# A change to a kernel

A Trainium2 kernel in raw Bass. Each change is traced through the code before it is run; then its result is given, and at the end why.

## The inputs

From the reference program:

~~~python
D_MODEL = 1024
BATCH = 1
SEQ = 256
DEPTH = 2
HEAD_DIM = 64
N_HEADS_DIFF = 4
N_HEADS_FOX = 4
N_HEADS_SB = 4
N_HEADS_DSA = 4
N_IDX_HEADS = 8
IDX_DIM = 64
TOPK_MAX = 256
ROPE_THETA = 500000.0
ROPE_DIM = HEAD_DIM // 4
Q_BLOCK = 128
D_FF = 2816
N_BRANCH = 4
NORM_EPS = 1e-6
SUBLN_EPS = 1e-5
W_DIFF = N_HEADS_DIFF * 2 * HEAD_DIM
W_FOX = N_HEADS_FOX * HEAD_DIM
W_SB = N_HEADS_SB * HEAD_DIM
W_DSA = N_HEADS_DSA * HEAD_DIM
IN_SPLITS = (
    W_DIFF, W_DIFF, W_DIFF,
    W_FOX, W_FOX, W_FOX, N_HEADS_FOX,
    W_SB, W_SB, W_SB,
    W_DSA, W_DSA, W_DSA, N_IDX_HEADS * IDX_DIM, IDX_DIM, N_IDX_HEADS,
)
IN_WIDTH = sum(IN_SPLITS)
DEPTH_2 = 1
CTX_LEN = 256
GRID_W = 64
H_A = 4
DK_A = 128
DV_A = 128
C_A = H_A * DV_A
SHORT_CONV = 5
CHUNK = 64
H_B = 8
N_B = 64
C_B = H_B * N_B
LORA_W = 64
LORA_A = 64
LORA_G = 128
A_COLS = 4 * C_A + 4 * H_A
B_COLS = 3 * C_B + 2 * LORA_W + 2 * LORA_A + LORA_G
IN_COLS = A_COLS + B_COLS + 2 * D_MODEL
N_GROUPS = 4
TOP_K = 2
def setup_inputs(seed=0):
    out = dict(first_inputs(seed))
    for name, value in second_inputs(seed + 1).items():
        if name != "x":
            out[name + "_2"] = value
    return out
def setup_inputs(seed=0):
    import zlib
    import numpy as np
    out = dict(_drawn_inputs(seed))
    spreads = {}
    factors = {'ffn1_norm': 3.379,
     'mix_norm': 2.924,
     'lam_q2': 7.79,
     'lam_k2': 3.192,
     'diff_gain': 5.582,
     'b_gate': 8.0,
     'ffn2_norm': 4.225,
     'ada_b_2': 5.162,
     'norm_mix_g_2': 3.646,
     'gdn_a_log_2': 3.123,
     'gdn_onorm_g_2': 7.61,
     'rwkv_w2_2': 6.528,
     'rwkv_a0_2': 8.0,
     'rwkv_k_k_2': 35.024,
     'rwkv_k_a_2': 4.048,
     'rwkv_lnx_g_2': 64.0,
     'rwkv_lnx_b_2': 64.0,
     'router_grp_b_2': 200.0,
     'router_exp_b_2': 56.832,
     'c_ctx_2': 4.399,
     'norm_ffn_g_2': 8.0,
     'router_grp_2': 4.484,
     'router_exp_2': 4.494,
     'moe_w_gate_2': 4.345,
     'moe_w_up_2': 4.003,
     'moe_w_down_2': 4.021}
    for name, (base, spread) in spreads.items():
        noise = np.random.default_rng([zlib.crc32(name.encode()), seed]).standard_normal(out[name].shape)
        drawn = base * np.exp(spread * noise) if base else spread * noise
        out[name] = __import__('jax').numpy.asarray(drawn.astype(out[name].dtype))
    for name, factor in factors.items():
        out[name] = (out[name] * factor).astype(out[name].dtype)
    return out
~~~

## The kernel

This version passes the check below. Parts that the changes do not touch are left out, as marked.

~~~python
import math
from contextlib import ExitStack
import numpy as np
import concourse.bass as bass
from concourse import mybir
F32 = mybir.dt.float32
F32R = mybir.dt.float32r
I32 = mybir.dt.int32
ALU = mybir.AluOpType
ACT = mybir.ActivationFunctionType
AXX = mybir.AxisListType.X
T = 256
# ... lines 13 to 20 left out
C_ID, C_ONE, C_TRI1, C_NGE, C_NONE = 0, 128, 256, 512, 640
C_CAUS, C_SBM = 768, 1152
C_PAIR = 1536
C_RW = 2048
# ... lines 25 to 29 left out
def constants():
    j = np.arange(128)[:, None]
    t = np.arange(128)[None, :]
    one = np.ones((128, 128))
# ... lines 34 to 42 left out
    same = j // 64 == t // 64
    put(C_RW, -DECAY * same * ((j < t) - 0.5), -DECAY * same * ((j <= t) - 0.5),
# ... lines 45 to 58 left out
SHARED = {name: sem for sem, names in dict(
    pe_once="lam cum ab ab_parts route ranks cw glo wide_c spread shifted own_rows own acc m5_rows", eg="dg", ed="dd", columns="merge mgate out2 conv shift z",
    rw_in="w_in ic_in cums bon_in k_in", gdn_in="re_gate cumg wide_g kk kb_t",
    act_once="lam_exp sine f_log g_log beta group_exp expert_exp spread_root end_root xd_out lnx_root o_root sil w2 low_act",
    rows="k_rows v_rows rv_rows o_rows u_rows back ob b_rows k_rows_r", h_high="d_high yk_high", h_silu="d_silu",
    padded="shift_pad", conv_silu="z_silu", copied_a="out_a x_in_a ctx_a", part_high="m_high y_high",
    gdn_exp="exp_c exp_d exp_g exp_tot", gdn_copy="kb_neg v_out", merge_a="yb mgated", rw_act="w_sig ic exps",
# ... lines 66 to 72 stand in the diff
        self.nc, self.stack, self.known = nc, stack, known
        self.sems, self.n, self.value = {}, {}, {}
    def sem(self, name):
        name = SHARED.get(name, name)
        if name not in self.sems:
            self.sems[name] = self.stack.enter_context(self.nc.semaphore("s_" + name))
        return self.sems[name]
    def did(self, name, *key, by=1):
        count = SHARED.get(name, name)
        self.n[count] = self.n.get(count, 0) + by
        self.value[(name, *key)] = self.n[count]
        return self.sem(name), by
    def at(self, name, *key):
        return self.sem(name), self.known[(name, *key)] if self.known else 1
# ... lines 87 to 90 left out
        self.engine, self.seen = engine, {}
    def wait_ge(self, sem, value):
        if self.seen.get(id(sem), 0) < value:
            self.engine.wait_ge(sem, value)
            self.seen[id(sem)] = value
# ... lines 96 to 110 left out
R_CV, R_MU, R_A0, R_KK, R_KA, R_RK, R_NM, R_NF, R_FG = (128 + r for r in (0, 60, 75, 83, 87, 91, 95, 103, 111))
# ... lines 112 to 127 left out
        for _ in range(n):
# ... lines 129 to 172 left out
def program(nc, A, out, known):
    stack = ExitStack()
    with stack:
        counts = Counts(nc, stack, known)
        did, at, upto = counts.did, counts.at, counts.upto
        PE, DV, AC, PO, SP = (Queue(x) for x in (nc.tensor, nc.vector, nc.scalar, nc.gpsimd, nc.sync))
        V, S, P, M = nc.vector, nc.scalar, nc.gpsimd, nc.tensor
# ... lines 180 to 188 left out
        HB = H[:, 1, :].rearrange("p (k n) -> p k n", k=KD)
# ... lines 190 to 194 left out
        def bank(product, *readers, among=every_bank):
            n = bank_at.get(among, 0)
            b = among[n % len(among)]
            bank_at[among] = n + 1
            for mark in bank_free[b]:
                PE.wait_ge(*at(*mark))
            bank_free[b] = readers
            bank_of[product] = b
            return PS[b]
        def ps_of(*product):
            return PS[bank_of[product]]
# ... lines 206 to 213 left out
        def cst(col, n=128):
            return CST[:, col:col + n]
        ident, ones = cst(C_ID), cst(C_ONE)
        def vec(r):
            return VEC[:, r // 128, r % 128:r % 128 + 1]
        def vec8(r):
            return VEC[:, r // 128, r % 128:r % 128 + 8]
        def mm(o, lhsT, rhs, start, stop):
            return M.matmul(o, lhsT, rhs, start=start, stop=stop, skip_group_check=True)
# ... lines 223 to 333 left out
        def load_ring(upto_job):
            while sent[0] < upto_job:
# ... lines 336 to 343 left out
                for i, (dst, src) in enumerate(fill(slots[slot])):
                    if i and one_by_one_from <= j < one_by_one_to:
                        SP.wait_ge(*at(f"ring{slot}", j, i - 1))
                    nc.sync.dma_start(dst, src).then_inc(*did(f"ring{slot}", j, i, by=16))
# ... lines 348 to 405 left out
        ANG = SM[:, 80:96].rearrange("p (t d) -> p t d", t=2)
        KI = SM[:, 96:112].bitcast(I32).rearrange("p (t d) -> p t d", t=2)
        MOD = SM[:, 956:1052].rearrange("p (c s) -> p c s", s=2)
        SCL = SM[:, 1052:1076].rearrange("p (i c) -> p i c", i=3)
        KF = SM[:, 112:128].rearrange("p (t d) -> p t d", t=2)
        RR = SM[:, 128:144].rearrange("p (t d) -> p t d", t=2)
# ... lines 412 to 445 left out
        def turn(product, readers, src, among=every_bank):
# ... lines 447 to 508 left out
        def angle_dve(part):
# ... lines 510 to 518 left out
            for j, shift in ((part, 0.25 * part),):
# ... lines 520 to 528 left out
                src = ANG
                for cc in (c1, c2, c3):
# ... lines 531 to 533 left out
                    src = RR
# ... lines 535 to 593 left out
        def ffn(f, ws, head, then):
# ... lines 595 to 599 left out
            def tensor():
# ... lines 601 to 618 left out
                for g2 in range(2):
                    bs = [bank(("down", f, 3 * g2 + 2, i // 2, i % 2), ("added", f, 4 * g2 + i)) for i in range(4)]
# ... lines 621 to 761 left out
        def project(l, PQK, VN, TMP, forget, ws, head):
            SPB, FX, FA, FE, _ = forget
# ... lines 764 to 773 left out
            def tensor():
                for gi, (a, bnd) in enumerate(GROUPS):
                    n = bnd - a
                    bs = [bank(("proj", l, gi, 1, t), (("seg_v", "seg_a")[t], l, gi)) for t in range(2)]
# ... lines 778 to 868 left out
        def attend(l, PQK, SG, VN, YT, ST, forget):
# ... lines 870 to 873 left out
            SPB, _, _, _, CQ = forget
# ... lines 875 to 929 left out
            def tensor():
# ... lines 931 to 945 left out
                for kind, h, phase in order:
# ... lines 947 to 1006 left out
                    elif kind in "abcd" and phase == 3:
                        col, ne, rw, _ = v_of(kind, h)
# ... lines 1009 to 1013 left out
            def scalar():
                for i in order_of:
                    if not (i // 2) % 2:
                        AC.wait_ge(*at("turned", l, "qk", i))
                        S.activation(QKT[:, i:i + 2, :].rearrange("p a n -> p (a n)"), ps_of("turned", l, "qk", i), ACT.Copy,
                                     scale=0.125 if src_of[i][2] else 1.0).then_inc(*did("qk_a", l, i))
# ... lines 1020 to 1064 left out
            def vector():
# ... lines 1066 to 1081 left out
                for kind, h, phase in order:
# ... lines 1083 to 1102 left out
                        V.tensor_tensor(Z, Z, ps_of("after", l, h)[:, 0:384], ALU.add).then_inc(*did("stuck_in", l, h))
                    elif kind in "abcd" and phase == 3:
                        _, _, rw, dst = v_of(kind, h)
# ... lines 1106 to 1196 left out
        def branches(l, SG, YT, ws, then):
# ... lines 1198 to 1201 left out
            def tensor():
# ... lines 1203 to 1221 left out
                for c2 in range(4):
                    hi, lo = ws.weights(2 + c2)
                    bs = [bank(("out", l, 2 * c2 + i), ("mixed_in", l, 2 * c2 + i)) for i in range(2)]
# ... lines 1225 to 1338 left out
        def modulate(area, head):
# ... lines 1340 to 1352 left out
            def scalar():
# ... lines 1354 to 1365 left out
                for c in range(KD):
                    AC.wait_ge(*at("unit_x", "n1", c))
                    S.activation(HA[:, c, :], UX[:, c, :], ACT.Identity, bias=MOD[:, c, 0:1],
                                 scale=SCL[:, 0, c:c + 1]).then_inc(*did("u_a", 0, c))
                for c in range(KD):
                    AC.wait_ge(*at("unit_x", "n2", c))
                    S.activation(HB[:, c, :], CS[:, c, :], ACT.Identity, bias=MOD[:, c, 1:2],
                                 scale=SCL[:, 1, c:c + 1]).then_inc(*did("u_a", 1, c))
# ... lines 1374 to 1416 left out
        HALVES = ((slice(0, 64), slice(64, 128)), (slice(64, 128), slice(0, 64)))
# ... lines 1418 to 1534 left out
        def gdn(area):
            QT, KT, KP, VP = area(0, 4, T), area(1024, 4, 2 * T), area(3072, 8, 2, 128), area(5120, 8, 2, 128)
            ZN, OA = area(7168, 4, 256), area(8192, 4, 256)
            PAD = [area(U0 + 520 * i, 520).rearrange("p (s n) -> p s n", s=2) for i in range(3)]
# ... lines 1539 to 1555 left out
            def conv_pe():
                for n in range(13):
# ... lines 1558 to 1578 left out
                    if n < 12:
                        i, j = divmod(n, 4)
                        ns = streams(n)
# ... lines 1582 to 1626 left out
            def conv_act():
                AC.wait_ge(*at("pad_zero", 2))
                for n in range(13):
# ... lines 1630 to 1660 left out
                    if n < 12:
                        ns = streams(n)
# ... lines 1663 to 1678 left out
            def conv_dve():
                for n in range(12):
# ... lines 1681 to 1704 left out
                    if n < 12:
                        i, j = divmod(n, 4)
                        ns = streams(n)
# ... lines 1708 to 1711 left out
                        for tap in range(5):
                            wv = vec(R_CV + 12 * tap + 4 * i + j)
                            src = PAD[n % 3][:, 0:ns, tap:tap + T]
# ... lines 1715 to 1740 left out
            solving, others = (0, 1, 2, 3), (4, 5, 6, 7)
# ... lines 1742 to 1770 left out
            def gates_pe():
                PE.wait_ge(*at("decay"))
                PE.wait_ge(*at("beta"))
                bs = [bank(("re_gate", q), ("g64", q)) for q in range(2)]
# ... lines 1775 to 1805 left out
            def gates_dve():
                dst = G64.rearrange("p i (s o) (e c) -> p e o i s c", o=2, e=2)
                for q in range(2):
                    src = ps_of("re_gate", q)[:, 0:64].rearrange("p (i s o e c) -> p e o i s c", i=2, s=4, o=2, e=2)
# ... lines 1810 to 1821 left out
                V.tensor_tensor(BG, G64[:, 1], EX[:, 0], ALU.mult).then_inc(*did("beta_g"))
# ... lines 1823 to 1859 left out
                V.tensor_scalar(u.E, u.D, 0.0, None, ALU.max).then_inc(*did("d_in", u.n, "e"))
# ... lines 1861 to 1863 left out
                    V.tensor_scalar(u.D, u.D, 0.0, None, ALU.min).then_inc(*did("d_in", u.n, "d"))
# ... lines 1865 to 1873 left out
            def form_pool(u):
# ... lines 1875 to 1877 left out
                PO.wait_ge(*at("g64", 1))
                e4 = u.E.rearrange("p (e c) n -> p e c n", e=2)
                P.tensor_tensor(e4, e4, strict, ALU.mult).then_inc(*did("gdn_pool"))
                PO.wait_ge(*upto("gdn_pool"))
                P.tensor_tensor(u.E, u.E, G64[:, 1, u.n].unsqueeze(2).broadcast_to([128, 4, 64]), ALU.mult).then_inc(
                    *did("masked_e", u.n))
                if u.lat:
                    PO.wait_ge(*at("exp_g", u.n))
                    d4 = u.D.rearrange("p (e c) n -> p e c n", e=2)
                    P.tensor_tensor(d4, d4, cst(C_Q64, 128).rearrange("p (e n) -> p e n", e=2).unsqueeze(2).broadcast_to(
                        [128, 2, 2, 64]), ALU.mult).then_inc(*did("masked_l", u.n))
            def form_dve(u):
                ps = ps_of("kk", u.n)
                DV.wait_ge(*at("kk", u.n))
                DV.wait_ge(*at("masked_e", u.n))
# ... lines 1893 to 1897 left out
                V.scalar_tensor_tensor(out=u.A, in0=ps[:, 0:256].rearrange("p (c n) -> p c n", c=4), scalar=-1.0, in1=u.E,
                                       op0=ALU.mult, op1=ALU.mult).then_inc(*did("neg_a", u.n))
                if u.lat:
                    DV.wait_ge(*at("masked_l", u.n))
                    V.tensor_tensor(u.DT, ps[:, 256:512].rearrange("p (c n) -> p c n", c=4), u.D, ALU.mult).then_inc(
                        *did("qk_dec", u.n))
            def decay_dve(u):
# ... lines 1905 to 1909 left out
                ins.then_inc(*did("q_dec", u.n))
            def scale_pool(u, e):
                if u.n > 3:
                    PO.wait_ge(*at("state", u.n - 4))
                else:
                    for mark in (("unit_k", 7), ("k_rows", 7, 1), ("v_rows", 11, 1), ("beta_g",)):
                        PO.wait_ge(*at(*mark))
# ... lines 1917 to 1922 left out
            def apply_pe(u):
                bs = [bank(("kb_t", u.n, p), ("kb_neg", u.n, p), among=others) for p in range(2)]
# ... lines 1925 to 1929 left out
            def apply_act(u):
# ... lines 1931 to 1933 left out
                for p in range(2):
                    S.activation(u.NKT[:, p], ps_of("kb_t", u.n, p)[:, 0:256].rearrange("p (c n) -> p c n", c=4), ACT.Copy,
                                 scale=-1.0).then_inc(*did("kb_neg", u.n, p))
# ... lines 1937 to 1948 left out
            def new_act(u):
# ... lines 1950 to 1952 left out
                S.activation(u.VNEW, heads4(ps_of("v_new", u.n)), ACT.Copy).then_inc(*did("v_out", u.n))
            def out_pe(u):
                ps = bank(("o", u.n), ("o_sum", u.n), among=others)
                PE.wait_ge(*at("v_out", u.n))
                PE.wait_ge(*at("q_dec", u.n))
# ... lines 1958 to 1973 left out
            def state_pe(u):
                bs = [bank(("state", u.n, p), ("s", u.n), among=others) for p in range(2)]
# ... lines 1976 to 2082 left out
            def tail_act(x):
# ... lines 2084 to 2086 left out
                if x == 6:
                    AC.wait_ge(*at("o_square"))
                    S.activation(SS, SS, ACT.Sqrt, bias=EPS[:, 0:1], scale=1.0 / 128).then_inc(*did("o_root"))
# ... lines 2090 to 2154 left out
                order += [tuple(x) for x in slot if x]
            return order
        def rwkv(area, tail_pe, tail_act, tail_dve):
            OA, OAT = area(8192, 4, 2, 128), area(0, 4, T)
            RT, KT, VP, KKT = area(1024, 4, T), area(2048, 4, 2 * T), area(4096, 8, 4, 64), area(6144, 4, 2 * T)
# ... lines 2160 to 2167 stand in the diff
            SX = [area(15616 + 512 * i, 2, T) for i in (1, 2, 0)]
            VTT, KKS, KKR = (area(x, 2, 512) for x in (17664, 19712, 21760))
            BLK = area(27904, 128)
            EARLY = [area(x, 512) for x in (23808, 24320, 25856, 26368)]
            def rw(v):
# ... lines 2173 to 2175 left out
            def shifted(n):
                i, j = divmod(n, 4)
                return (RT[:, j, :] if i == 0 else KT[:, j, :] if i == 1 else VTT[:, j % 2, :] if i == 2 else
                        (TW, ALO, GLO)[j])
            def shift_pe():
                for n in range(16):
                    tail_pe(n)
                    i, j = divmod(n, 4)
                    if n < 15:
# ... lines 2185 to 2187 left out
                        ns = streams(n)
                        ps = bank(("shift", n), ("shift_pad", n))
                        for k in range(KD):
                            ins = mm(ps[:, 0:T * ns].rearrange("p (s n) -> p s n", s=ns), sv[:, k, 128 * j:128 * j + 128],
                                     uT(k, ns), k == 0, k == KD - 1)
# ... lines 2193 to 2199 left out
                    if n == 9:
                        PE.wait_ge(*at("o_gated"))
                        bs = [bank(("turned", "o", p), ("o_rows", p)) for p in range(2)]
                        for c in range(2):
                            for k in range(4):
                                for p, (own, _) in enumerate(HALVES):
                                    ins = mm(bs[p][:, 256 * c + 64 * k:256 * c + 64 * k + 64], OA[own, k, c, :],
                                             cst(C_I64, 64)[own, :], True, True)
                        ins.then_inc(*did("turned", "o", 1))
                    if 9 <= n < 13:
                        vj = n - 9
                        PE.wait_ge(*at("moved", 8 + vj))
                        ps = bank(("turned", "rv", vj), ("rv_rows", vj))
                        for k in range(8):
                            for own, _ in HALVES:
                                ins = mm(ps[own, 64 * k:64 * k + 64], VTT[own, vj % 2, 64 * k:64 * k + 64],
                                         cst(C_I64, 64)[own, :], True, True)
                        ins.then_inc(*did("turned", "rv", vj))
            def shift_act():
                AC.wait_ge(*at("shift_zero", 2))
                for n in range(15):
                    tail_act(n)
                    i, j = divmod(n, 4)
# ... lines 2223 to 2229 stand in the diff
                        if kj >= 2:
                            AC.wait_ge(*at("unit_kk", kj - 2))
                        S.activation(KKS[:, kj % 2, :], KKT[:, kj, :], ACT.Square).then_inc(*did("squared", "kk", kj))
                    if n == 9:
                        AC.wait_ge(*at("turned", "o", 1))
                        for p in range(2):
                            S.activation(OAT.rearrange("p (c e) n -> p e c n", e=2)[:, p], ps_of("turned", "o", p).rearrange(
                                "p (c n) -> p c n", c=2), ACT.Copy).then_inc(*did("o_rows", p))
                    if 9 <= n < 13:
                        vj = n - 9
                        AC.wait_ge(*at("turned", "rv", vj))
                        S.activation(VP[:, :, vj, :], ps_of("turned", "rv", vj).rearrange("p (k n) -> p k n", k=8),
                                     ACT.Copy).then_inc(*did("rv_rows", vj))
                    if n < 15:
                        pd, ps = PAD[n % 3], ps_of("shift", n)
                        AC.wait_ge(*at("shift", n))
                        if n >= 3:
                            AC.wait_ge(*at("moved", n - 3))
                        ins = S.activation(pd[:, 0, 1:257].rearrange("p (w r) -> p w r", r=4), rw(ps[:, 0:T]), ACT.Copy)
                        if streams(n) == 2:
                            ins = S.activation(pd[:, 1, 1:257], ps[:, T:2 * T], ACT.Copy)
                        ins.then_inc(*did("shift_pad", n))
                    if 6 <= n < 10:
# ... lines 2253 to 2259 stand in the diff
                DV.wait_ge(*upto("v"))
                for i in range(2):
                    ins = V.memset(BLK[64 * i:64 * i + 64, 64 * i:64 * i + 64], 1.0)
                ins.then_inc(*did("blk"))
                for n in range(15):
                    tail_dve(n)
                    i, j = divmod(n, 4)
                    if n == 13:
# ... lines 2268 to 2276 stand in the diff
                        DV.wait_ge(*at("rstd", f"kk{kj}"))
                        V.tensor_tensor(KKT[:, kj, :], KKT[:, kj, :], KKR[:, kj % 2, :], ALU.mult).then_inc(
                            *did("unit_kk", kj))
                    if n < 15:
                        ns = streams(n)
                        pd, sx = PAD[n % 3], SX[n % 3]
                        DV.wait_ge(*at("shift_sum", n))
                        V.scalar_tensor_tensor(out=sx[:, 0:ns, :], in0=sx[:, 0:ns, :], scalar=0.5, in1=pd[:, 0:ns, 1:257],
                                               op0=ALU.mult, op1=ALU.subtract).then_inc(*did("v"))
                        DV.wait_ge(*upto("v"))
                        if i == 2 and j >= 2:
# ... lines 2288 to 2296 stand in the diff
                                *did("kk_in", j))
            def shift_pool():
                PO.wait_ge(*at("v_new", 5))
                PO.wait_ge(*at("o", 5))
                PO.wait_ge(*at("q_dec", 7))
# ... lines 2302 to 2312 stand in the diff
                    if n >= 3:
                        PO.wait_ge(*at("moved", n - 3))
                    P.tensor_tensor(SX[n % 3][:, 0:ns, :], PAD[n % 3][:, 0:ns, 0:256], PAD[n % 3][:, 0:ns, 2:258],
                                    ALU.add).then_inc(*did("shift_sum", n))
                    if n == 13:
                        PO.wait_ge(*upto("low_rank"))
                        PO.wait_ge(*at("shift", 13))
                        P.tensor_copy(G2, EARLY[2]).then_inc(*did("g2"))
# ... lines 2321 to 2324 left out
            SG_, PR, E3, IC = area(U0, 512), area(U0, 4, 128), area(U0 + 512, 4, 128), area(U0 + 1024, 4, 128)
            solving, kept, others = (0, 1, 2, 3), (4,), (5, 6, 7)
# ... lines 2327 to 2330 left out
            for i in range(8):
                u = Unit()
                s, dr = divmod(i, 2)
                u.first, u.last, u.dr, u.t = s == 0, s == 3, dr, token_tile(dr, s)
                u.lat, u.ts = u.t in LAT, slice(128 * u.t, 128 * u.t + 128)
                u.rr = slice(64 * dr, 64 * dr + 64)
# ... lines 2337 to 2363 left out
            def pairs_pe(what, i, x):
# ... lines 2365 to 2380 left out
                        ins = mm(ps[:, 0:T], sv[:, k, 128 * (i % 4):128 * (i % 4) + 128], HA[:, k, :], k == 0, k == KD - 1)
                    if x:
                        ins.then_inc(*did("mgate", 0, i))
                elif what == "gate1":
                    gate1_pe(i, others)
                elif what == "prep" and x == 0:
# ... lines 2387 to 2394 stand in the diff
                    for c in range(4):
                        ins = mm(ps[:, 128 * c:128 * c + 128], A2[u.rr, 128 * c:128 * c + 128], ALO[u.rr, u.ts],
                                 True, True)
# ... lines 2398 to 2409 stand in the diff
                    for q in range(2):
                        for c in range(4):
                            for own, _ in HALVES:
                                ins = mm(ps[own, 4 * q + c:4 * q + c + 1], PR[own, c, 64 * q:64 * q + 64],
                                         ones[own, 0:1], True, True)
                    ins.then_inc(*did("bon_in", i))
                elif what == "rows":
                    pb = bank(("b_in", i), ("b_rows", i), among=others)
                    pk = bank(("k_in", i), ("k_rows_r", i), among=others)
                    PE.wait_ge(*at("bt", i))
                    PE.wait_ge(*at("kt", i))
                    for o in range(2):
                        for c in range(4):
                            at_ = slice(256 * o + 64 * c, 256 * o + 64 * c + 64)
                            for ps, src in ((pb, u.BTT), (pk, u.KTT)):
                                for own, _ in HALVES:
                                    ins = mm(ps[own, at_], src[own, c, u.at64[o]], cst(C_I64, 64)[own, :], True, True)
                                if (o, c) == (1, 3) and src is u.KTT:
                                    ins.then_inc(*did("k_in", i))
                                yield
                elif what == "products":
                    PE.wait_ge(*at("bt", i))
                    PE.wait_ge(*at("kt", i))
                    for b in range(2):
                        ps = bank(("pair", i, x, b), ("masked", i, x, b), among=others)
# ... lines 2435 to 2525 left out
            def scan_act():
                for what, i, x in (piece for together in order for piece in together):
                    u = units[i]
                    if what == "merge0":
# ... lines 2530 to 2532 left out
                        S.activation(YBR[i % 2], ps_of("merge", 0, i)[:, 0:T], ACT.Copy).then_inc(*did("yb", 0, i))
                    elif what == "gate0" and x:
                        AC.wait_ge(*at("mgate", 0, i))
                        if i > 1:
                            AC.wait_ge(*at("weighed_b", 0, i - 2))
                        S.activation(SGB[i % 2], ps_of("mgate", 0, i)[:, 0:T], ACT.Sigmoid).then_inc(*did("mgated", 0, i))
                    elif what == "gate1":
                        gate1_act(i)
# ... lines 2541 to 2547 stand in the diff
                        S.activation(SG_, ps_of("w_in", i), ACT.Sigmoid).then_inc(*did("w_sig", i))
                    elif what == "prep" and x == 1:
                        if i:
                            AC.wait_ge(*at("bt0", i - 1))
                        AC.wait_ge(*at("ic_in", i))
                        for c in range(4):
                            ins = S.activation(IC[:, c, :], ps_of("ic_in", i)[:, 128 * c:128 * c + 128], ACT.Sigmoid,
                                               bias=vec(R_A0 + 4 * u.dr + c))
# ... lines 2556 to 2560 left out
                        for c in range(4):
                            ins = S.activation(u.KTT[:, c, :], IC[:, c, :], ACT.Identity, bias=OMK[:, c:c + 1],
                                               scale=vec(R_KA + c))
                        ins.then_inc(*did("kt0", i))
                        if i == 0:
                            AC.wait_ge(*at("moved", 14))
                            S.activation(GLO, GLO, ACT.Sigmoid).then_inc(*did("low_act", 14))
                    elif what == "prep" and x == 2:
                        if i:
                            AC.wait_ge(*at("kt", i - 1))
# ... lines 2571 to 2580 stand in the diff
                            AC.wait_ge(*at("rw_state", i - 2, 1))
                        AC.wait_ge(*at("k_in", i))
                        S.activation(u.BN, ps_of("b_in", i).rearrange("p (o c n) -> p o c n", o=2, c=4),
                                     ACT.Copy).then_inc(*did("b_rows", i))
                        S.activation(u.KNN, ps_of("k_in", i).rearrange("p (o c n) -> p o c n", o=2, c=4),
                                     ACT.Copy).then_inc(*did("k_rows_r", i))
# ... lines 2587 to 2592 left out
                    elif what == "early":
# ... lines 2594 to 2596 left out
                        S.activation(u.RH[x], ps_of("rh_in", i, x)[:, 0:256].rearrange("p (c n) -> p c n", c=4),
                                     ACT.Copy).then_inc(*did("rh", i, x))
                    elif what == "solved":
# ... lines 2600 to 2602 left out
                        S.activation(u.UU[x], ps_of("uu_in", i, x)[:, 0:256].rearrange("p (c n) -> p c n", c=4),
                                     ACT.Copy).then_inc(*did("uu", i, x))
            def scan_dve():
                for what, i, x in (piece for together in order for piece in together):
                    u = units[i]
                    if what == "prep" and x == 3:
                        DV.wait_ge(*at("exps", i, 1))
                        DV.wait_ge(*at("unit_kk", 3))
                        DV.wait_ge(*at("moved", 14))
                        DV.wait_ge(*at("a2"))
                        if i > 2:
                            DV.wait_ge(*at(*units[i - 3].free))
                        V.tensor_copy(u.E1L, u.ARR.rearrange("p c s (q n) -> p c s q n", q=2)[
                            :, :, 1, :, 63 if u.dr == 0 else 0]).then_inc(*did("e1l", i))
# ... lines 2617 to 2622 left out
                        V.tensor_tensor(u.BTT, u.BTT, E3, ALU.mult).then_inc(*did("bt", i))
                    elif what == "prep" and x == 4:
                        DV.wait_ge(*at("kt0", i))
                        V.tensor_tensor(u.KTT, u.KTT, KT[:, :, u.ts], ALU.mult).then_inc(*did("v"))
# ... lines 2627 to 2632 left out
                    elif what == "prep" and x == 5:
# ... lines 2634 to 2637 left out
                        else:
                            DV.wait_ge(*at("bon", u.other))
                            V.tensor_tensor(b4, b4, p4, ALU.add).then_inc(*did("bon", i))
                    elif what == "prep" and x == 6:
                        V.tensor_tensor(u.KTT, u.KTT, E3, ALU.mult).then_inc(*did("kt", i))
# ... lines 2643 to 2665 left out
                    elif what == "out" and u.lat:
                        y = YA[:, u.k[x], :, :]
                        src = ps_of("rw_out", i, x)[:, 0:256].rearrange("p (c n) -> p c n", c=4)
                        DV.wait_ge(*at("rw_out", i, x))
                        if u.other is None:
                            DV.wait_ge(*at("weighed_b", 0, 7))
                            V.tensor_copy(y, src).then_inc(*did("ya", i, x))
                        else:
                            DV.wait_ge(*at("ya", u.other, 1))
                            V.tensor_tensor(y, y, src, ALU.add).then_inc(*did("ya", i, x))
                    elif what == "state" and not (u.last and x):
                        pv = ps_of("rw_state", i, x)[:, 0:256].rearrange("p (c n) -> p c n", c=4)
# ... lines 2678 to 2680 left out
                        if u.first and x == 0:
                            V.tensor_tensor(u.S, pv, keep, ALU.mult).then_inc(*did("rw_s", i, x))
                        else:
                            DV.wait_ge(*at("rw_s", *before(i, x)))
                            V.tensor_tensor(u.S, u.S, pv, ALU.add).then_inc(*did("v"))
                            DV.wait_ge(*upto("v"))
                            V.tensor_tensor(u.S, u.S, keep, ALU.mult).then_inc(*did("rw_s", i, x))
            def scan_pool():
                for what, i, x in (piece for together in order for piece in together):
                    u = units[i]
                    if what == "weigh":
                        PO.wait_ge(*at("mgated", 0, i))
                        if i > 3:
                            PO.wait_ge(*at("kt", 3))
                        P.tensor_tensor(Y0[i], YBR[i % 2], SGB[i % 2], ALU.mult).then_inc(*did("weighed_b", 0, i))
                    elif what == "prep" and x == 3:
                        PO.wait_ge(*at("unit_kk", 3))
                        if i > 1:
                            PO.wait_ge(*at("k_in", i - 2))
                            PO.wait_ge(*at("pair", i - 2, 1, 1))
                        PO.wait_ge(*at("ic", i))
                        P.tensor_tensor(u.BTT, IC, KKT[:, :, u.ts], ALU.mult).then_inc(*did("bt0", i))
# ... lines 2703 to 2713 left out
        def merge(area, Y0, SG1, gate1_pe, gate1_act):
# ... lines 2715 to 2717 left out
            G2 = HB.rearrange("p k n -> p (k n)")[:, 1024:1536].rearrange("p (c e n) -> p e c n", c=4, e=2)
# ... lines 2719 to 2725 left out
            def tensor():
# ... lines 2727 to 2729 left out
                ins.then_inc(*did("shifted"))
# ... lines 2731 to 2741 left out
                PE.wait_ge(*at("low_act", 14))
                PE.wait_ge(*at("g2"))
# ... lines 2744 to 2778 left out
            def scalar():
                gate1_act(4)
                AC.wait_ge(*at("lnx_square"))
                S.activation(VA, VA, ACT.Sqrt, bias=E64, scale=1.0 / 64).then_inc(*did("lnx_root"))
# ... lines 2783 to 2791 left out
            def vector():
# ... lines 2793 to 2810 left out
                DV.wait_ge(*at("shifted"))
                V.tensor_tensor(RTB, RTB, ps_of("shifted")[:, 0:36], ALU.add).then_inc(*did("rt_bias"))
# ... lines 2813 to 2837 left out
                V.tensor_tensor(own, ps_of("own")[:, 0:128].rearrange("p (a c) -> p a c", c=8),
                                IN_16.unsqueeze(1).broadcast_to([128, 16, 8]), ALU.mult).then_inc(*did("own_out"))
# ... lines 2840 to 2851 left out
            def gpsimd():
                PO.wait_ge(*at("kt", 7))
                PO.wait_ge(*at("bon_in", 7))
                for dst, src in ((LG, A["rwkv_lnx_g_2"][0]), (LB, A["rwkv_lnx_b_2"][0])):
                    for p, (own, _) in enumerate(HALVES):
                        for c in range(4):
                            P.dma_start(dst[own, 64 * c:64 * c + 64], src[128 * c + 64 * p:128 * c + 64 * p + 64].partition_broadcast(
                                64)).then_inc(*did("lnx", by=16))
# ... lines 2860 to 2882 left out
        class Route:
# ... lines 2884 to 2958 left out
            def places_act(self):
                AC.wait_ge(*at("rstd_x"))
                for c in (0, 4):
                    for t in LAT:
                        AC.wait_ge(*at("turned", "u", t, c))
                        S.activation(self.UT[:, t].rearrange("p k q -> p q k")[:, 16 * c:16 * c + 64, :],
                                     ps_of("turned", "u", t, c).rearrange("p (q k) -> p q k", k=KD), ACT.Identity,
                                     scale=self.rs[:, t:t + 1]).then_inc(*did("u_rows", t, c))
# ... lines 2967 to 3090 left out
        def gathered(route):
# ... lines 3092 to 3187 left out
            def scalar():
# ... lines 3189 to 3195 left out
                PV = OWN.rearrange("p (k s) -> p k s", s=2)
# ... lines 3197 to 3278 left out
        def dense(route):
# ... lines 3280 to 3328 left out
            def scalar():
                PV = OWN.rearrange("p (k s) -> p k s", s=2)
                AC.wait_ge(*at("owned"))
                for k in range(KD):
                    AC.wait_ge(*at("xd", k))
                    S.activation(XM[:, k, :], ps_of("xd", k)[:, 0:T], ACT.Identity, bias=PV[:, k, 1:2],
                                 scale=PV[:, k, 0:1]).then_inc(*did("xd_out", k))
# ... lines 3336 to 3366 left out
        class Finish:
# ... lines 3368 to 3387 left out
            def act(self):
# ... lines 3389 to 3400 left out
                for c in (0, 4):
                    AC.wait_ge(*at("turned", st, 0, c))
                    S.activation(self.YO[:, 0, 128 * c:128 * c + 512], ps_of("turned", st, 0, c), ACT.Identity,
                                 scale=self.rs[:, 0:1]).then_inc(*did("out_a", st, 0, c))
# ... lines 3405 to 3478 left out
    for _ in range(2):
# ... lines 3480 to 3486 left out
~~~

## The check

Each version is built for the chip and then run in the instruction-level simulator with its race detector on. The run must end, and the outputs must be finite and agree with the reference within bounds. A version can fail by a data race, a semaphore race, a deadlock, NaN or inf, wrong values, a read of memory that it has not written, or a refusal by the build. The simulator fills memory that was never written with NaN and refuses most reads of bytes that still belong to an earlier tile. The race detector takes semaphore waits and drains, with what follows from them, as order. Queue order serves between TensorE's matmuls and transposes, except in the row-tile case below; on another engine it does not order a compute instruction's write after an earlier compute instruction's read, whatever the distance. It also counts as data races, when nothing orders them, two engines on one PSUM bank and 32-partition quadrant, reads included; two matmuls from different row tiles of one tiling mode into one bank and quadrant; and two Pool instructions in which different Q7 cores both read or both write the same 16 partitions, the cores being counted from each operand's start partition. A wait on an engine's compute instruction covers its earlier compute instructions. Most reads of SBUF or PSUM bytes last written under another tensor's name are refused, padding included.

## Change 1, to the kernel above

~~~diff
--- before.py
+++ after.py
@@ -66,7 +66,7 @@
     dve_once="ab_rows lam_dot lam_diff nlam angle by_row dup f_in soft_f iw cq eps blk decay g_in mod scl o_square o_gated "
              "renorm_sq lnx_square a2 logits group_in expert_in combined rank known chosen picked cw_in cw_out cb_t own_in own_16 own_out owned sums rt_bias rt_w rstd_x grouped",
     copied_v="x_in ctx_v out_v vec", h_low="d_low", h_scaled="c_scaled d_scaled", part_low="m_low y_low", taps="moved",
-    unit_k="unit_kk kk_in", gdn_v="neg_a beta_g cumg_out qk_dec q_dec g64 d_in", pad_zero="shift_zero g2 sil_zero", gdn_mask="masked_e masked_l",
+    unit_k="unit_kk kk_in", gdn_v="neg_a beta_g cumg_out qk_dec q_dec g64 d_in", pad_zero="shift_zero shift_ones low_rank_zero g2 sil_zero", gdn_mask="masked_e masked_l",
     gdn_rows="kb k_dec", inv_0="inv_own", rw_v="bt kt pr bon e1l both yb_v").items() for name in names.split()}
 class Counts:
     def __init__(self, nc, stack, known):
@@ -2160,8 +2160,9 @@
             TW, ALO, GLO, YA = area(8192, 2 * T), area(8704, 2 * T), area(9216, T), area(9472, 4, 4, 64)
             U0 = 11520
             low_rank = HB.rearrange("p k n -> p (k n)")
-            W2, A2, G2 = (low_rank[:, 512 * i:512 * i + 512] for i in range(3))
-            W0 = [low_rank[64 * i:64 * i + 1, 1536:2048] for i in range(2)]
+            A2, G2 = (low_rank[:, 512 * i:512 * i + 512] for i in (1, 2))
+            W2 = [low_rank[:, 1536 * d:1536 * d + 512] for d in range(2)]
+            TWD = [TW, cst(C_NGE, 512)]
             OMK = SM[:, 1244:1248]
             BON = SM[:, 1248:1264].rearrange("p (k c) -> p k c", k=4)
             PAD = [area(10496 + 516 * i, 516).rearrange("p (s n) -> p s n", s=2) for i in (1, 2, 0)]
@@ -2223,7 +2224,7 @@
                     if n == 14:
                         AC.wait_ge(*upto("low_rank"))
                         AC.wait_ge(*at("shift", 13))
-                        S.activation(W2, EARLY[0], ACT.Copy).then_inc(*did("w2"))
+                        S.activation(W2[0], EARLY[0], ACT.Copy).then_inc(*did("w2"))
                     if 5 <= n < 9:
                         kj = n - 5
                         AC.wait_ge(*at("kk_in", kj))
@@ -2253,7 +2254,9 @@
                         root_act(f"kk{n - 6}", 512, 1.0, EPS[:, 0:1], KKR[:, n % 2, :])
                     if n == 12:
                         AC.wait_ge(*at("moved", n))
-                        S.activation(TW, TW, ACT.Tanh).then_inc(*did("low_act", n))
+                        for d, (own, _) in enumerate(HALVES):
+                            ins = S.activation(TWD[d][own], TWD[d][own], ACT.Tanh)
+                        ins.then_inc(*did("low_act", n))
             def shift_dve():
                 V.tensor_scalar(OMK, VEC[:, 1, R_KA - 128:R_KA - 124], -1.0, 1.0, ALU.mult, ALU.add)
                 V.memset(BLK, 0.0).then_inc(*did("v"))
@@ -2268,9 +2271,7 @@
                         DV.wait_ge(*upto("low_rank"))
                         DV.wait_ge(*at("shift", 13))
                         V.tensor_copy(A2, EARLY[1])
-                        for x in range(2):
-                            ins = V.tensor_copy(W0[x], EARLY[3][64 * x:64 * x + 1, :])
-                        ins.then_inc(*did("a2"))
+                        V.tensor_copy(W2[1], EARLY[3]).then_inc(*did("a2"))
                     if 6 <= n < 10:
                         kj = n - 6
                         root_dve(f"kk{kj}", KKR[:, kj % 2, :])
@@ -2288,9 +2289,17 @@
                             DV.wait_ge(*at("turned", "rv", j - 2))
                         if n == 12:
                             DV.wait_ge(*at("turned", "o", 1))
-                        V.scalar_tensor_tensor(out=shifted(n).rearrange("p (s n) -> p s n", s=ns), in0=sx[:, 0:ns, :],
-                                               scalar=vec(R_MU + n), in1=pd[:, 0:ns, 1:257], op0=ALU.mult,
-                                               op1=ALU.add).then_inc(*did("moved", n))
+                            DV.wait_ge(*at("shift_ones"))
+                            V.memset(TWD[0][64:128, :], 1.0)
+                            for d, (own, _) in enumerate(HALVES):
+                                ins = V.scalar_tensor_tensor(out=TWD[d][own].rearrange("p (s n) -> p s n", s=ns),
+                                                             in0=sx[own, 0:ns, :], scalar=vec(R_MU + n)[own], in1=pd[own, 0:ns, 1:257],
+                                                             op0=ALU.mult, op1=ALU.add)
+                            ins.then_inc(*did("moved", n))
+                        else:
+                            V.scalar_tensor_tensor(out=shifted(n).rearrange("p (s n) -> p s n", s=ns), in0=sx[:, 0:ns, :],
+                                                   scalar=vec(R_MU + n), in1=pd[:, 0:ns, 1:257], op0=ALU.mult,
+                                                   op1=ALU.add).then_inc(*did("moved", n))
                         if i == 1:
                             DV.wait_ge(*at("moved", n))
                             V.tensor_scalar(KKT[:, j, :], KT[:, j, :], vec(R_KK + j), None, ALU.mult).then_inc(
@@ -2302,11 +2311,16 @@
                 PO.wait_ge(*at("level_a", "g", 7, 5))
                 for i in range(3):
                     P.memset(PAD[i], 0.0).then_inc(*did("shift_zero", i))
-                for dst, src in ((EARLY[0], A["rwkv_w2_2"][0].rearrange("d r c -> (d r) c")),
-                                 (EARLY[1], A["rwkv_a2_2"][0].rearrange("d r c -> (d r) c")), (EARLY[2], A["rwkv_g2_2"][0]),
-                                 (EARLY[3][0:1, :], A["rwkv_w0_2"][0, 0:1, :]),
-                                 (EARLY[3][64:65, :], A["rwkv_w0_2"][0, 1:2, :])):
+                P.memset(TWD[1], 1.0).then_inc(*did("shift_ones"))
+                for d in range(2):
+                    P.memset(EARLY[3 * d], 0.0).then_inc(*did("low_rank_zero", d))
+                PO.wait_ge(*at("low_rank_zero", 1))
+                for dst, src in ((EARLY[0][0:64, :], A["rwkv_w2_2"][0, 0]), (EARLY[3][64:128, :], A["rwkv_w2_2"][0, 1]),
+                                 (EARLY[1], A["rwkv_a2_2"][0].rearrange("d r c -> (d r) c")), (EARLY[2], A["rwkv_g2_2"][0])):
                     P.dma_start(dst, src).then_inc(*did("low_rank", by=16))
+                for d, (_, other) in enumerate(HALVES):
+                    P.dma_start(EARLY[3 * d][other.start:other.start + 1, :], A["rwkv_w0_2"][0, d:d + 1, :]).then_inc(
+                        *did("low_rank", by=16))
                 for n in range(15):
                     ns = streams(n)
                     PO.wait_ge(*at("shift_pad", n))
@@ -2387,8 +2401,7 @@
                     for mark in (("low_act", 12), ("w2",), ("a2",)):
                         PE.wait_ge(*at(*mark))
                     ps = bank(("w_in", i), ("w_sig", i), among=others)
-                    mm(ps[:, :], TW[u.rr, u.ts], W2[u.rr, :], True, False)
-                    mm(ps[:, :], ones[64 * u.dr:64 * u.dr + 1, :], W0[u.dr], False, True).then_inc(*did("w_in", i))
+                    mm(ps[:, :], TWD[u.dr][:, u.ts], W2[u.dr], True, True).then_inc(*did("w_in", i))
                 elif what == "prep" and x == 1:
                     ps = bank(("ic_in", i), ("ic", i), among=others)
                     PE.wait_ge(*at("moved", 13))
@@ -2398,12 +2411,13 @@
                     ins.then_inc(*did("ic_in", i))
                 elif what == "prep" and x == 2:
                     PE.wait_ge(*at("w_sig", i))
-                    for p in range(2):
-                        ps = bank(("cums", i, p), ("exps", i, p), among=others)
-                        for c in range(2):
-                            ins = mm(ps[:, 256 * c:256 * c + 256], SG_[:, 128 * (2 * p + c):128 * (2 * p + c) + 128],
-                                     cst(C_RW + 256 * u.dr, 256), True, True)
-                        ins.then_inc(*did("cums", i, p))
+                    bs = [bank(("cums", i, p), ("exps", i, p), among=others) for p in range(2)]
+                    for c in range(4):
+                        for p, (own, _) in enumerate(HALVES):
+                            ins = mm(bs[p][:, 128 * c:128 * c + 128].rearrange("p (s n) -> p s n", s=2),
+                                     SG_[own, 128 * c:128 * c + 128],
+                                     cst(C_RW + 256 * u.dr, 256).rearrange("p (s n) -> p s n", s=2)[own, :, own], True, True)
+                    ins.then_inc(*did("cums", i))
                 elif what == "prep" and x == 5:
                     ps = bank(("bon_in", i), ("bon", i), among=others)
                     PE.wait_ge(*at("pr", i))
@@ -2541,7 +2555,7 @@
                     elif what == "prep" and x == 0:
                         AC.wait_ge(*at("moved", 13))
                         if i:
-                            AC.wait_ge(*at("cums", i - 1, 1))
+                            AC.wait_ge(*at("cums", i - 1))
                             if units[i - 1].lat:
                                 AC.wait_ge(*at("bon_in", i - 1))
                         AC.wait_ge(*at("w_in", i))
@@ -2571,10 +2585,10 @@
                         if i > 2:
                             AC.wait_ge(*at(*units[i - 3].free))
                         for p in range(2):
-                            pv = ps_of("cums", i, p).rearrange("p (c s n) -> p c s n", c=2, s=2)
-                            AC.wait_ge(*at("cums", i, p))
-                            S.activation(u.ARR[:, 2 * p:2 * p + 2, :, :], pv, ACT.Exp)
-                            S.activation(E3[:, 2 * p:2 * p + 2, :], pv[:, :, 1, :], ACT.Exp, scale=-1.0).then_inc(
+                            pv, own = ps_of("cums", i, p).rearrange("p (c s n) -> p c s n", c=4, s=2), HALVES[p][0]
+                            AC.wait_ge(*at("cums", i))
+                            S.activation(u.ARR[:, :, :, own], pv, ACT.Exp)
+                            S.activation(E3[:, :, own], pv[:, :, 1, :], ACT.Exp, scale=-1.0).then_inc(
                                 *did("exps", i, p))
                     elif what == "rows":
                         if i > 1:
~~~

### Trace

1. The hunks in order.
 - SHARED: `shift_ones` and `low_rank_zero` join the `pad_zero` semaphore.
 - Views: `W2` becomes two [128,512] views of `low_rank`, at columns 0 and 1536. `W0` goes. `TWD` pairs `TW` with CST columns 512 to 1023.
 - `shift_act`: `W2[0]` copy, and a split Tanh.
 - `shift_dve`: `W2[1]` copied whole from `EARLY[3]`. At n = 12 a wait, a memset and two half-partition instructions.
 - `shift_pool`: one ones-memset, two zero-memsets, a wait, six DMAs instead of five.
 - PE: one K=128 matmul for `w_in`. `cums` is built per 64-row half into two banks, with one increment.
 - ACT: waits on `cums` lose their last key, and the `exps` views are reshaped.

2. Does the augmented product equal the old pair of matmuls? For d = 0, `HALVES[0]` is own 0:64, other 64:128. `EARLY[0]` is zeroed, rows 0:64 get `rwkv_w2_2[0, 0]`, and row `other.start` = 64 gets `w0[0]`. `TWD[0]` holds tanh data in rows 0:64 and 1.0 in rows 64:128. The sum is tanh·w2 + 1·w0 + 63 terms of 1·0. For d = 1, `EARLY[3]` has w2[1] in rows 64:128 and w0[1] in row 0; `TWD[1]` has data in 64:128 and ones in 0:64. The algebra is the same, with the bias counted once in each direction.

3. Are all DMA bytes ordered after the zeros? `PO.wait_ge(*at("low_rank_zero", 1))` stands before the first `P.dma_start`, and the wait on the second memset covers the first. The weight and bias rows are disjoint in each buffer (0:64 with 64; 64:128 with 0). The readers use `upto("low_rank")`, whose total is now 6·16 = 96. Its body is left out; all six DMAs are emitted before the loop, as the five were.

4. `EARLY[3]` formerly touched partitions 0 and 64 only; now all 128 are memset and copied. Could another holder of area 26368 to 26879 be hit? The printed neighbours are `EARLY[2]`, ending at 26368, and `BLK`, starting at 27904. The old rows already spanned all 512 columns, and the entry waits on `v_new`, `o`, `q_dec` and `level_a` stand before the memsets. A gdn buffer using all partitions there that these waits do not cover would already have clashed with rows 0 and 64. Closed, as far as the printed lines go.

5. `W2[1]` is HB columns 1536:2048, within 8·256 = 2048, and disjoint from A2 (512:1024) and G2 (1024:1536). HB is still a matmul operand for two-stream products, so when may it be overwritten? At n = 13 DVE waits `at("shift", 13)`, which covers the earlier PE products. `GLO` has only T columns, so n = 14 has one stream. `a2` is on the second of two DVE copies, so the PE wait on `a2` covers both.

6. `TWD[1]` overwrites CST columns 512 to 1023: `C_NGE`, `C_NONE` and the first 256 columns of `C_CAUS`. Does anyone still need them? Besides `C_NGE` in the new `TWD`, the names printed in gdn, rwkv and merge are `ones` (128 to 255), `C_Q64`, `C_I64` and `C_RW` (2048). `C_TRI1` ends at 512, so it is untouched. `C_Q64` and `C_I64` are defined in lines left out, but the named blocks fill the space up to `C_RW`. The masks belong to attention, which is finished; the Pool waits on late PE and DVE marks come after it. Any later user would be in a left-out line.

7. Who writes `TWD` before the PE read? Pool sets all of `TWD[1]` to 1.0 (`shift_ones`). DVE waits for that at n = 12 and overwrites rows 64:128. `TWD[0]` is `TW`, which overlays OA at 8192; DVE waits `at("turned", "o", 1)` before the memset of rows 64:128 and the write of rows 0:64. `moved` 12 is on the last DVE instruction and covers the memset. ACT waits it, does both halves of Tanh, and `low_act` 12 covers both. PE waits `low_act` 12. The chain Pool to DVE to ACT to PE is complete. `streams(12)` must be 2, as `TW` has 2T columns, so the rearrange fits.

8. Operand legality of the half instructions: `sx[own]`, `pd[own]`, `vec(R_MU + n)[own]` and the output all start at partition 0, or all at 64. The Trainium skill (VectorE) warns of two SBUF inputs in different quadrants; here they agree. For `w_in`, lhsT from CST with rhs from HB is the pairing that `ones` with `W0` had, and `TW` with HB was used too. K=128, M=128, N=512 fits one bank.

9. `cums` values: C_RW carries `same`, so contributions between 64-token halves are zero. For p = 0: lhsT `SG_[0:64, 128c:...]`, rhs [64, 2, 64] from `[own, :, own]`, output columns 128c to 128c+127 as (s, n). c = 3 ends at 512. ACT reads `c=4, s=2` with n = 64 and writes `u.ARR[:, :, :, own]`, shape [128,4,2,64]. `E3[:, :, own]` is [128,4,64] from s = 1. The layout agrees for both halves.

10. Do the row tiles collide? p = 0 uses rows 0:64 and writes only `bs[0]`; p = 1 uses rows 64:128 and writes only `bs[1]`. `others` has three banks, so consecutive calls differ. The Trainium skill (PSUM) makes different row tiles in one bank the hazard, and no bank sees both here. Earlier products in either bank are ordered by the reader wait in `bank`. All matmuls are start and stop, so clearing written-bits harms no open sum.

11. One `cums` increment on the last matmul covers all eight, since the Trainium skill (TensorE) says MATMULs complete in program order. Both ACT trips wait on it. `SG_` reuse waits `at("cums", i - 1)`. PR overlays `SG_`; DVE's `exps` wait at x = 3 follows `cums`. Does moving the second bank's wait ahead of the first matmuls make a cycle? Between `exps` 0 and 1 ACT holds only the reads of these banks, so the old reader of `bs[1]` had to precede them anyway. No cycle.

12. Shared `pad_zero` counts: `shift_zero` takes three, then `shift_ones`, then two zeros, then `g2`, all on Pool in that order. The waits take their values from the known table, and in the printed lines no engine but Pool increments this semaphore.

13. Weighing: no printed line yields a fault. The riskiest new access is the rewrite of CST 512:1024; its order is closed by `DV.wait_ge(*at("shift_ones"))` and the `low_act` chain, while later use of those masks is unseen. The memset dtype of CST is also unseen. The forecast is a pass.

Verdict before the run: it passes the check (chance of passing: 82 in 100).

### Result

The version passed the check. It also gave the right result on a Trainium2 chip.

## Why change 1 passed

A near version failed with a data race:

~~~text
RaceCondition: Serialization hazard (Pool instruction with Q7 core 4 writing SBUF partitions 64-79 then Pool instruction with Q7 core 0 writing SBUF partitions 64-79): the earlier instruction is Pool instruction #269 and engine Pool is only synchronized with Pool instructions through #266 when the current instruction issues; two Q7 cores both reading, or both writing, the same 16 SBUF partitions at the same time can corrupt data and hang the Pool engine (seen on trn2 hardware). Make the Pool engine wait for the earlier instruction's completion before it issues the current one.
Earlier instruction:
[cut]
~~~

From that version to this one:

~~~diff
--- before.py
+++ after.py
@@ -2312,12 +2312,12 @@
                 for i in range(3):
                     P.memset(PAD[i], 0.0).then_inc(*did("shift_zero", i))
-                P.memset(TWD[1][0:64, :], 1.0).then_inc(*did("shift_ones"))
-                for d, (_, other) in enumerate(HALVES):
-                    P.memset(EARLY[3 * d][other], 0.0).then_inc(*did("low_rank_zero", d))
+                P.memset(TWD[1], 1.0).then_inc(*did("shift_ones"))
+                for d in range(2):
+                    P.memset(EARLY[3 * d], 0.0).then_inc(*did("low_rank_zero", d))
+                PO.wait_ge(*at("low_rank_zero", 1))
                 for dst, src in ((EARLY[0][0:64, :], A["rwkv_w2_2"][0, 0]), (EARLY[3][64:128, :], A["rwkv_w2_2"][0, 1]),
                                  (EARLY[1], A["rwkv_a2_2"][0].rearrange("d r c -> (d r) c")), (EARLY[2], A["rwkv_g2_2"][0])):
                     P.dma_start(dst, src).then_inc(*did("low_rank", by=16))
                 for d, (_, other) in enumerate(HALVES):
-                    PO.wait_ge(*at("low_rank_zero", d))
                     P.dma_start(EARLY[3 * d][other.start:other.start + 1, :], A["rwkv_w0_2"][0, d:d + 1, :]).then_inc(
                         *did("low_rank", by=16))
~~~

The weakest place was the run of Pool memsets that nothing separates. `P.memset(PAD[i], 0.0)`, `P.memset(TWD[1], 1.0)` and `P.memset(EARLY[3 * d], 0.0)` follow one another with no wait. Here every operand starts at partition 0, so each Q7 core writes the same 16 partitions in all of them, and no two cores meet.

The near version zeroed only the `other` half: `EARLY[3 * d][other]`. For d = 0 that starts at partition 64. Cores are counted from the operand's start, so core 0 wrote 64-79, which core 4 writes in an operand starting at 0. That is the message's pair. The earlier instruction, #269, is likely a `PAD` memset, since Pool was synchronized only through #266. The rule comes from the check's text and the message. The Trainium skill (GPSIMD) adds that consecutive Pool instructions are no barrier between cores.

Whole-buffer zeroing covers the weight rows too, so `PO.wait_ge(*at("low_rank_zero", 1))` now precedes the first DMA. It covers both memsets and keeps the zeros from landing on the weights. The bias row then meets 1.0 in `TWD`, and the other 63 rows add zero.

The trace in hindsight. Step 3 closes one half of the real risk: the wait on the second zero-memset before all six DMAs. The other half was never tested: steps 3 and 12 follow the Pool memsets, but no step counts Q7 cores from the operands' start partitions, the hazard that stopped the near version. Step 13 ranks the rewrite of CST 512 to 1023 as riskiest instead.

Steps 4 and 6 rest partly on left-out lines, for other holders of the `EARLY[3]` columns and later users of the masks; step 13 also leaves the memset dtype open. The pass and the right result on the chip settle these for this kernel. Step 10's separate banks per row half was a real risk, closed correctly.

To carry over. When a change adds Pool memsets with no wait between them, count the Q7 cores from each operand's start partition: an operand that starts at 0 and reaches past 64, and one that starts at 64, put different cores on the same 16 partitions.
